# A change to a kernel

A Trainium2 kernel in Tile. Each change is traced through the code before it is run; then its result is given, and at the end why.

## The inputs

From the reference program:

~~~python
D_MODEL = 1024
BATCH = 1
SEQ = 1024
DEPTH = 2
N_META = 16
NORM_EPS = 1e-6
SSM_D_INNER = 2 * D_MODEL
SSM_HEAD_DIM = 64
SSM_HEADS = SSM_D_INNER // SSM_HEAD_DIM
SSM_GROUPS = 4
SSM_HEADS_PER_GROUP = SSM_HEADS // SSM_GROUPS
SSM_STATE = 128
SSM_CONV = 4
SSM_CHUNK = 256
SSM_CONV_DIM = SSM_D_INNER + 2 * SSM_GROUPS * SSM_STATE
SSM_IN_DIM = SSM_D_INNER + SSM_CONV_DIM + SSM_HEADS
SB_HEAD_DIM = 64
SB_HEADS = D_MODEL // SB_HEAD_DIM
SB_WIDTH = SB_HEADS * SB_HEAD_DIM
SB_Q_BLOCK = 128
D_FF = 256 * ((8 * D_MODEL // 3 + 255) // 256)
FFN_CONV = 3
kernel_name = 'hybrid_ssd_stickbreaking_yoco'
_drawn_inputs = setup_inputs
def setup_inputs(seed: int = 0) -> dict:
    key = jax.random.key(seed)
    ks = jax.random.split(key, 32)
    n_a = DEPTH // 2
    n_b = DEPTH - n_a
    f32 = jnp.float32
    def nrm(k, shape, scale):
        return jax.random.normal(k, shape, f32) * scale
    def gain(k, shape):
        return 1.0 + 0.02 * jax.random.normal(k, shape, f32)
    dt0 = jnp.exp(jax.random.uniform(ks[6], (n_a, SSM_HEADS), f32, np.log(1e-3), np.log(1e-1)))
    dt_bias = dt0 + jnp.log(-jnp.expm1(-dt0))
    return {
        'x': jax.random.normal(ks[0], (BATCH, SEQ, D_MODEL), f32),
        'meta_tokens': nrm(ks[1], (N_META, D_MODEL), 1.0),
        'ssd_norm': gain(ks[2], (n_a, D_MODEL)),
        'ssd_w_in': nrm(ks[3], (n_a, D_MODEL, SSM_IN_DIM), D_MODEL ** -0.5),
        'ssd_conv_w': nrm(ks[4], (n_a, SSM_CONV, SSM_CONV_DIM), SSM_CONV ** -0.5),
        'ssd_conv_b': nrm(ks[5], (n_a, SSM_CONV_DIM), 0.02),
        'ssd_dt_bias': dt_bias,
        'ssd_a_log': jnp.log(jax.random.uniform(ks[7], (n_a, SSM_HEADS), f32, 1.0, 16.0)),
        'ssd_d_skip': jax.random.uniform(ks[8], (n_a, SSM_HEADS), f32, 0.5, 1.5),
        'ssd_gate_norm': gain(ks[9], (n_a, SSM_D_INNER)),
        'ssd_w_out': nrm(ks[10], (n_a, SSM_D_INNER, D_MODEL), SSM_D_INNER ** -0.5),
        'kv_norm': gain(ks[11], (D_MODEL,)),
        'w_kv': nrm(ks[12], (D_MODEL, 2 * SB_WIDTH), D_MODEL ** -0.5),
        'sb_norm': gain(ks[13], (n_b, D_MODEL)),
        'sb_w_q': nrm(ks[14], (n_b, D_MODEL, SB_WIDTH), D_MODEL ** -0.5),
        'sb_w_o': nrm(ks[15], (n_b, SB_WIDTH, D_MODEL), SB_WIDTH ** -0.5),
        'ffn_norm': gain(ks[16], (DEPTH, D_MODEL)),
        'ffn_w_up': nrm(ks[17], (DEPTH, D_MODEL, 2 * D_FF), D_MODEL ** -0.5),
        'ffn_conv_w': nrm(ks[18], (DEPTH, FFN_CONV, 2 * D_FF), FFN_CONV ** -0.5),
        'ffn_conv_b': nrm(ks[19], (DEPTH, 2 * D_FF), 0.02),
        'ffn_w_down': nrm(ks[20], (DEPTH, D_FF, D_MODEL), D_FF ** -0.5),
        'final_norm': gain(ks[21], (D_MODEL,)),
    }
def setup_inputs(seed=0):
    import zlib
    import numpy as np
    out = dict(_drawn_inputs(seed))
    spreads = {}
    factors = {'ssd_gate_norm': 3.409,
     'kv_norm': 6.223,
     'sb_norm': 8.0,
     'ffn_norm': 3.678,
     'ffn_conv_b': 3.706,
     'final_norm': 2.754}
    for name, (base, spread) in spreads.items():
        noise = np.random.default_rng([zlib.crc32(name.encode()), seed]).standard_normal(out[name].shape)
        drawn = base * np.exp(spread * noise) if base else spread * noise
        out[name] = jnp.asarray(drawn.astype(out[name].dtype))
    for name, factor in factors.items():
        out[name] = (out[name] * factor).astype(out[name].dtype)
    return out
~~~

## The kernel

This version passes the check below.

~~~python
from contextlib import ExitStack
import concourse.bass as bass
import concourse.tile as tile
from concourse import mybir
from concourse._compat import with_exitstack
F32 = mybir.dt.float32
F32R = mybir.dt.float32r
AF = mybir.ActivationFunctionType
ALU = mybir.AluOpType
P = 128
D = 1024
KD = D // P
META = 16
SEQ = 1024
L = META + SEQ
EPS = 1e-6
CB = 116
CH = [(c * CB, min(CB, L - c * CB)) for c in range(9)]
TT = [(0, 348), (348, 348), (696, 344)]
TW = 352
HALO = 4
GROUPS = 4
GH = 8
HEADS = GROUPS * GH
DI = 2048
ST = 128
FF = 2816
KF = FF // P
PAIRS = 8
SCALE = 0.125
NEG = -1.0e30
_PAR = {}
_n = 0
for _name, _w in (
    ("ssd_norm", KD), ("ffn_norm0", KD), ("ffn_norm1", KD), ("kv_norm", KD), ("sb_norm", KD), ("final_norm", KD),
    ("gate_norm", 16), ("ssd_conv_b", 24), ("ssd_conv_w", 24 * 4),
    ("ffn_conv_b0", 44), ("ffn_conv_b1", 44), ("ffn_conv_w0", 44 * 3), ("ffn_conv_w1", 44 * 3),
):
    _PAR[_name] = (_n, _w)
    _n += _w
NPAR = _n
class Trunk:
    def __init__(self, ctx, tc, a):
        self.tc, self.nc, self.a = tc, tc.nc, a
        nc = self.nc
        self.cp = ctx.enter_context(tc.tile_pool(name="cp", bufs=1))
        self.tp = ctx.enter_context(tc.tile_pool(name="tp", bufs=84))
        self.up = ctx.enter_context(tc.tile_pool(name="up", bufs=8))
        self.wp = ctx.enter_context(tc.tile_pool(name="wp", bufs=3))
        self.mp = ctx.enter_context(tc.tile_pool(name="mp", bufs=4, space=bass.MemoryType.PSUM))
        self.sp = ctx.enter_context(tc.tile_pool(name="sp", bufs=4, space=bass.MemoryType.PSUM))
        self.dp = ctx.enter_context(tc.tile_pool(name="dp", bufs=1, space=bass.MemoryType.DRAM))
        self.n = 0
        self.consts()
    def nm(self, s):
        self.n += 1
        return f"{s}_{self.n}"
    def T(self, s, dt=F32):
        return self.tp.tile([P, TW], dt, tag="T", name=self.nm(s))
    def tmp(self, s):
        return self.up.tile([P, TW], F32, tag="U", name=self.nm(s))
    def mm(self, s="mm"):
        return self.mp.tile([P, 512], F32, tag="mm", name=self.nm(s))
    def sm(self, s="sm"):
        return self.sp.tile([P, 512], F32, tag="sm", name=self.nm(s))
    def par(self, name, i=0, w=1):
        o, _ = _PAR[name]
        return self.params[:, o + i : o + i + w]
    def consts(self):
        nc, cp = self.nc, self.cp
        self.params = cp.tile([P, NPAR], F32, tag="params", name="params")
        nc.gpsimd.dma_start(self.params, self.a["params"])
        self.ident = cp.tile([P, P], F32, tag="ident", name="ident")
        nc.gpsimd.memset(self.ident, 0.0)
        nc.gpsimd.affine_select(out=self.ident, in_=self.ident, compare_op=ALU.not_equal, fill=1.0, base=0,
                                pattern=[[-1, P]], channel_multiplier=1)
        self.mean_d = cp.tile([P, P], F32, tag="mean_d", name="mean_d")
        nc.vector.memset(self.mean_d, 1.0 / D)
        self.mean_g = cp.tile([P, P], F32, tag="mean_g", name="mean_g")
        nc.vector.memset(self.mean_g, GROUPS / DI)
        self.one = cp.tile([P, 1], F32, tag="one", name="one")
        nc.vector.memset(self.one, 1.0)
        self.zero = cp.tile([P, HALO], F32, tag="zero", name="zero")
        nc.vector.memset(self.zero, 0.0)
        self.dmask = cp.tile([P, CB], F32, tag="dmask", name="dmask")
        nc.gpsimd.memset(self.dmask, 0.0)
        nc.gpsimd.affine_select(out=self.dmask, in_=self.dmask, compare_op=ALU.is_ge, fill=NEG, base=0,
                                pattern=[[1, CB]], channel_multiplier=-1)
        self.seen = cp.tile([P, CB], F32, tag="seen", name="seen")
        nc.gpsimd.memset(self.seen, 1.0)
        nc.gpsimd.affine_select(out=self.seen, in_=self.seen, compare_op=ALU.is_gt, fill=0.0, base=0,
                                pattern=[[-1, CB]], channel_multiplier=1)
        self.unseen = cp.tile([P, CB], F32, tag="unseen", name="unseen")
        nc.gpsimd.memset(self.unseen, 0.0)
        nc.gpsimd.affine_select(out=self.unseen, in_=self.unseen, compare_op=ALU.is_gt, fill=1.0, base=0,
                                pattern=[[-1, CB]], channel_multiplier=1)
    def load_w(self, src, n, gain=None, pool=None, tags=("wh", "wl"), bufs=None):
        nc = self.nc
        pool = pool or self.wp
        w32 = self.wp.tile([P, 1024], F32, tag="w32", name=self.nm("w32"))
        nc.sync.dma_start(w32[:, :n], src)
        if gain is not None:
            v = w32[:, :n].rearrange("p (k c) -> p k c", k=KD)
            g = gain.unsqueeze(2).to_broadcast([P, KD, n // KD])
            nc.gpsimd.tensor_tensor(v, v, g, op=ALU.mult)
        wh = pool.tile([P, 1024], F32R, tag=tags[0], name=self.nm("wh"))
        wl = pool.tile([P, 1024], F32R, tag=tags[1], name=self.nm("wl"))
        nc.scalar.activation(wh[:, :n], w32[:, :n], AF.Copy)
        nc.vector.tensor_tensor(wl[:, :n], w32[:, :n], wh[:, :n].bitcast(F32), op=ALU.subtract)
        return wh, wl
    def mm3(self, out, wh, wl, uh, ul, first, last):
        mm = self.nc.tensor.matmul
        mm(out, wh, uh, start=first, stop=False)
        mm(out, wh, ul, start=False, stop=False)
        mm(out, wl, uh, start=False, stop=last)
    def split(self, t, n, s):
        nc = self.nc
        hi, lo = self.T(s + "h", F32R), self.T(s + "l", F32R)
        nc.scalar.activation(hi[:, :n], t[:, :n], AF.Copy)
        nc.vector.tensor_tensor(lo[:, :n], t[:, :n], hi[:, :n].bitcast(F32), op=ALU.subtract)
        return hi, lo
    def rstd(self, acc, n, mean):
        nc = self.nc
        ps = self.sm("ms")
        nc.tensor.matmul(ps[:, :n], mean, acc[:, :n], start=True, stop=True)
        y, b = self.tmp("y"), acc
        nc.scalar.activation(y[:, :n], ps[:, :n], AF.Ln)
        nc.scalar.activation(y[:, :n], y[:, :n], AF.Exp, scale=-0.5)
        nc.vector.tensor_tensor(b[:, :n], y[:, :n], y[:, :n], op=ALU.mult)
        nc.vector.tensor_tensor(b[:, :n], b[:, :n], ps[:, :n], op=ALU.mult)
        nc.vector.tensor_scalar(b[:, :n], b[:, :n], -0.5, 1.5, op0=ALU.mult, op1=ALU.add)
        nc.vector.tensor_tensor(y[:, :n], y[:, :n], b[:, :n], op=ALU.mult)
        return y
    def square_sum(self, tiles, n, width):
        nc = self.nc
        acc = None
        for i, t in enumerate(tiles):
            q = self.tmp("sq")
            nc.scalar.activation(q[:, :n], t[:, :n], AF.Square)
            if i == 0:
                acc = q
            elif i == 1:
                nc.vector.scalar_tensor_tensor(acc[:, :n], acc[:, :n], EPS * width / P, q[:, :n], op0=ALU.add, op1=ALU.add)
            else:
                nc.vector.tensor_tensor(acc[:, :n], acc[:, :n], q[:, :n], op=ALU.add)
        return acc
    def norm(self, h, j, gain, prev, halo=True):
        nc = self.nc
        n = TT[j][1]
        r = self.rstd(self.square_sum([h[k][j] for k in range(KD)], n, D), n, self.mean_d)
        out = []
        for k in range(KD):
            u = self.tmp("u")
            if gain is None:
                nc.vector.tensor_tensor(u[:, :n], h[k][j][:, :n], r[:, :n], op=ALU.mult)
            else:
                nc.vector.scalar_tensor_tensor(u[:, :n], h[k][j][:, :n], self.par(gain, k), r[:, :n], op0=ALU.mult, op1=ALU.mult)
            hi, lo = self.T("uh", F32R), self.T("ul", F32R)
            if halo:
                for t, i in ((hi, 0), (lo, 1)):
                    src = self.zero if j == 0 else prev[k][i][:, TT[j - 1][1] : TT[j - 1][1] + HALO].bitcast(F32)
                    nc.scalar.activation(t[:, :HALO], src, AF.Copy)
            nc.scalar.activation(hi[:, HALO : HALO + n], u[:, :n], AF.Copy)
            nc.vector.tensor_tensor(lo[:, HALO : HALO + n], u[:, :n], hi[:, HALO : HALO + n].bitcast(F32), op=ALU.subtract)
            out.append((hi, lo))
        return out
    def project(self, w, u, j, halo, m=P, kb=KD):
        n = TT[j][1]
        ps = self.mm()
        o, e = HALO - halo, HALO + n
        for k in range(kb):
            hi, lo = u[j][k]
            self.mm3(ps[:m, : halo + n], w[0][:, k * m : k * m + m], w[1][:, k * m : k * m + m], hi[:, o:e], lo[:, o:e], k == 0, k == kb - 1)
        return ps
    def conv(self, ps, out, n, taps, halo, wcol, bcol):
        nc = self.nc
        o = halo - taps + 1
        nc.scalar.activation(out, ps[:, o : o + n], AF.Identity, scale=wcol(0), bias=bcol)
        for i in range(1, taps):
            nc.vector.scalar_tensor_tensor(out, ps[:, o + i : o + i + n], wcol(i), out, op0=ALU.mult, op1=ALU.add)
    def load_x(self, pool):
        nc, a = self.nc, self.a
        h = [[None] * 3 for _ in range(KD)]
        for j in range(3):
            xs = []
            for c in range(3 * j, 3 * j + 3):
                t0, n = CH[c]
                xt = pool.tile([P, 1024], F32, tag="D", name=self.nm("xin"))
                if c == 0:
                    nc.sync.dma_start(xt[:META, :], a["meta"])
                    nc.scalar.dma_start(xt[META:n, :], a["x"][: n - META, :])
                else:
                    (nc.sync if c % 2 else nc.scalar).dma_start(xt[:n, :], a["x"][t0 - META : t0 - META + n, :])
                xs.append(xt)
            for k in range(KD):
                ps = self.mm("xT")
                for i in range(3):
                    n = CH[3 * j + i][1]
                    nc.tensor.transpose(ps[:, i * CB : i * CB + n], xs[i][:n, k * P : k * P + P], self.ident[:n, :n])
                t = self.T("h")
                n = TT[j][1]
                if k % 2:
                    nc.scalar.activation(t[:, :n], ps[:, :n], AF.Copy)
                else:
                    nc.vector.tensor_copy(t[:, :n], ps[:, :n])
                h[k][j] = t
        return h
    def spill(self, tiles, name, js=range(3)):
        d = self.dp.tile([len(tiles), P, L], F32, tag=name, name=name)
        for j in js:
            self.spill_tile(tiles, d, j)
        return d
    def spill_tile(self, tiles, d, j):
        t0, n = TT[j]
        for k in range(len(tiles)):
            self.nc.gpsimd.dma_start(d[k, :, t0 : t0 + n], tiles[k][j][:, :n])
    def fetch(self, d, k, j, s):
        t0, n = TT[j]
        t = self.T(s)
        self.nc.sync.dma_start(t[:, :n], d[k, :, t0 : t0 + n])
        return t
    def accumulate(self, h, f, j, w, ks):
        n = TT[j][1]
        ps = self.mm("acc")
        for i, (wt, (hi, lo)) in enumerate(ks):
            wh, wl = w(i, f)
            self.mm3(ps[:, :n], wh, wl, hi[:, :n], lo[:, :n], i == 0, i == len(ks) - 1)
        self.nc.vector.tensor_tensor(h[f][j][:, :n], h[f][j][:, :n], ps[:, :n], op=ALU.add)
    def dt_rows(self, u, pool):
        nc, cp, a = self.nc, self.cp, self.a
        H = HEADS
        w = self.load_w(a["w_dt"], KD * H)
        def row(s):
            return pool.tile([P, 1044], F32, tag=s, name=self.nm(s), bufs=1)
        v, e, s, q = row("rv"), row("re"), row("rs"), row("rq")
        for j in range(3):
            t0, n = TT[j]
            ps = self.project(w, u, j, 0, m=H)
            nc.scalar.activation(v[:H, t0 : t0 + n], ps[:H, :n], AF.Identity, bias=self.dtb)
        R = slice(0, H), slice(0, L)
        tt, stt, ts = nc.vector.tensor_tensor, nc.vector.scalar_tensor_tensor, nc.vector.tensor_scalar
        stt(e[R], v[R], -1.0, v[R], op0=ALU.mult, op1=ALU.min)
        nc.scalar.activation(e[R], e[R], AF.Exp)
        ts(q[R], e[R], 2.0, None, op0=ALU.add)
        nc.vector.reciprocal(q[R], q[R])
        tt(s[R], e[R], q[R], op=ALU.mult)
        tt(e[R], s[R], s[R], op=ALU.mult)
        ts(q[R], e[R], 1.0 / 17.0, None, op0=ALU.mult)
        for c in (15, 13, 11, 9, 7, 5, 3):
            stt(q[R], q[R], 1.0 / c, e[R], op0=ALU.add, op1=ALU.mult)
        stt(q[R], q[R], 1.0, s[R], op0=ALU.add, op1=ALU.mult)
        ts(q[R], q[R], 2.0, None, op0=ALU.mult)
        stt(v[R], v[R], 0.0, q[R], op0=ALU.max, op1=ALU.add)
        ts(e[R], v[R], self.aneg, None, op0=ALU.mult)
        nc.gpsimd.memset(q[R], 1.0)
        nc.gpsimd.memset(q[:H, 0:L:CB], 0.0)
        nc.vector.tensor_tensor_scan(s[R], q[R], e[R], 0.0, ALU.mult, ALU.add)
        nc.scalar.activation(e[R], s[R], AF.Exp)
        nb = 8 * CB
        end = s[:H, CB - 1 : nb : CB].unsqueeze(2).to_broadcast([H, 8, CB])
        tt(q[:H, :nb].rearrange("h (c l) -> h c l", c=8), end, s[:H, :nb].rearrange("h (c l) -> h c l", c=8), op=ALU.subtract)
        nt = L - nb
        tt(q[:H, nb:L], s[:H, L - 1 : L].to_broadcast([H, nt]), s[:H, nb:L], op=ALU.subtract)
        nc.scalar.activation(q[R], q[R], AF.Exp)
        tt(q[R], q[R], v[R], op=ALU.mult)
        last = pool.tile([H, 8], F32, tag="rlast", name="rlast", bufs=1)
        nc.vector.tensor_copy(last, e[:H, CB - 1 : nb : CB])
        self.acs_d = self.dp.tile([H, L], F32, tag="acs_d", name="acs_d")
        self.ea_d = self.dp.tile([H, L], F32, tag="ea_d", name="ea_d")
        cd_d = self.dp.tile([H, 8], F32, tag="cd_d", name="cd_d")
        nc.gpsimd.dma_start(self.acs_d, s[R])
        nc.gpsimd.dma_start(self.ea_d, e[R])
        nc.gpsimd.dma_start(cd_d, last)
        self.cd = cp.tile([P, H, 8], F32, tag="cd", name="cd")
        nc.gpsimd.dma_start(self.cd, cd_d.unsqueeze(0).to_broadcast([P, H, 8]))
        self.cols = cp.tile([P, 9, 3, H], F32, tag="cols", name="cols")
        for c, (t0, n) in enumerate(CH):
            ps = self.sm("cols")
            for i, src in enumerate((v, s, q)):
                nc.tensor.transpose(ps[:n, i * H : i * H + H], src[:H, t0 : t0 + n], self.ident[:H, :H])
            nc.vector.tensor_copy(self.cols[:n, c].rearrange("p i h -> p (i h)"), ps[:n, : 3 * H])
    def in_block(self, u, col, cv):
        nc = self.nc
        w = self.load_w(self.a["w_in"][col // P], D)
        out = []
        for j in range(3):
            n = TT[j][1]
            ps = self.project(w, u, j, HALO)
            t = self.T("xbc")
            self.conv(ps, t[:, :n], n, 4, HALO, lambda i: self.par("ssd_conv_w", cv * 4 + i), self.par("ssd_conv_b", cv))
            nc.scalar.activation(t[:, :n], t[:, :n], AF.Silu)
            out.append(t)
        return out
    def in_group(self, u, g):
        x = [self.in_block(u, DI + (4 * g + q) * P, 4 * g + q) for q in range(4)]
        b = self.in_block(u, 2 * DI + g * P, 16 + g)
        c = self.in_block(u, 2 * DI + (GROUPS + g) * P, 20 + g)
        return x, b, c
    def ssd(self, g, x, bt, ct, pool):
        nc = self.nc
        h0 = GH * g
        tt = nc.vector.tensor_tensor
        state = None
        for c, (t0, n) in enumerate(CH):
            j, o = c // 3, (c % 3) * CB
            e = o + n
            dk = pool.tile([P, 1024], F32, tag="D", name=self.nm("D"))
            dk = dk[:n, : GH * n].rearrange("p (h l) -> p h l", h=GH)
            nc.sync.dma_start(dk, self.acs_d[h0 : h0 + GH, t0 : t0 + n].unsqueeze(0).to_broadcast([n, GH, n]))
            acs = self.cols[:n, c, 1, h0 : h0 + GH]
            for i in range(GH):
                nc.vector.scalar_tensor_tensor(dk[:, i, :], dk[:, i, :], acs[:, i : i + 1], self.dmask[:n, :n], op0=ALU.subtract, op1=ALU.min)
            nc.scalar.activation(dk, dk, AF.Exp)
            pcb = self.sm("cb")
            nc.tensor.matmul(pcb[:n, :n], bt[j][:, o:e], ct[j][:, o:e], start=True, stop=True)
            tt(dk, dk, pcb[:n, :n].unsqueeze(1).to_broadcast([n, GH, n]), op=ALU.mult)
            if c:
                ce = pool.tile([P, GH * CB], F32, tag="E", name=self.nm("E"), bufs=2)
                ce = ce[:, : GH * n].rearrange("p (h l) -> p h l", h=GH)
                nc.sync.dma_start(ce, self.ea_d[h0 : h0 + GH, t0 : t0 + n].unsqueeze(0).to_broadcast([P, GH, n]))
                nc.gpsimd.tensor_tensor(ce, ce, ct[j][:, o:e].unsqueeze(1).to_broadcast([P, GH, n]), op=ALU.mult)
            px = self.sm("px")
            for q in range(4):
                nc.tensor.transpose(px[:n, q * P : q * P + P], x[q][j][:, o:e], self.ident)
            px = px[:n].rearrange("p (h d) -> p h d", h=GH)
            xdt = pool.tile([P, GH, 64], F32, tag="xdt", name=self.nm("xdt"), bufs=2)
            tt(xdt[:n], px, self.cols[:n, c, 0, h0 : h0 + GH].unsqueeze(2).to_broadcast([n, GH, 64]), op=ALU.mult)
            py = self.sm("y")
            for i in range(GH):
                q, r = i // 2, 64 * (i % 2)
                y = py[r : r + 64, q * CB : q * CB + n]
                nc.tensor.matmul(y, xdt[:n, i, :], dk[:, i, :], start=True, stop=c == 0)
                if c:
                    nc.tensor.matmul(y, state[:, i, :], ce[:, i, :], start=False, stop=True)
            if c < 8:
                xde = pool.tile([P, GH, 64], F32, tag="xde", name=self.nm("xde"), bufs=2)
                tt(xde[:n], px, self.cols[:n, c, 2, h0 : h0 + GH].unsqueeze(2).to_broadcast([n, GH, 64]), op=ALU.mult)
                pb = self.sm("pb")
                nc.tensor.transpose(pb[:n, :P], bt[j][:, o:e], self.ident)
                bk = pool.tile([P, P], F32, tag="bk", name=self.nm("bk"), bufs=2)
                nc.scalar.activation(bk[:n], pb[:n, :P], AF.Copy)
                ps = self.sm("S")
                nc.tensor.matmul(ps, bk[:n], xde[:n].rearrange("p h d -> p (h d)"), start=True, stop=True)
                new = pool.tile([P, GH, 64], F32, tag="state", name=self.nm("state"), bufs=2)
                psv = ps.rearrange("p (h d) -> p h d", h=GH)
                if c == 0:
                    nc.scalar.activation(new, psv, AF.Copy)
                else:
                    tt(new, state, self.cd[:, h0 : h0 + GH, c].unsqueeze(2).to_broadcast([P, GH, 64]), op=ALU.mult)
                    tt(new, new, psv, op=ALU.add)
                state = new
            for q in range(4):
                nc.vector.scalar_tensor_tensor(x[q][j][:, o:e], x[q][j][:, o:e], self.dskip[:, 4 * g + q : 4 * g + q + 1],
                                               py[:, q * CB : q * CB + n], op0=ALU.mult, op1=ALU.add)
    def gate(self, u, g, x):
        nc = self.nc
        tt = nc.vector.tensor_tensor
        acc = [None] * 3
        for q in range(4):
            w = self.load_w(self.a["w_in"][4 * g + q], D)
            for j in range(3):
                n = TT[j][1]
                ps = self.project(w, u, j, 0)
                z = self.tmp("z")
                nc.scalar.activation(z[:, :n], ps[:, :n], AF.Silu)
                xq = x[q][j]
                tt(xq[:, :n], xq[:, :n], z[:, :n], op=ALU.mult)
                nc.scalar.activation(z[:, :n], xq[:, :n], AF.Square)
                if q == 0:
                    acc[j] = z
                elif q == 1:
                    nc.vector.scalar_tensor_tensor(acc[j][:, :n], acc[j][:, :n], EPS * (DI // GROUPS) / P, z[:, :n], op0=ALU.add, op1=ALU.add)
                else:
                    tt(acc[j][:, :n], acc[j][:, :n], z[:, :n], op=ALU.add)
        for j in range(3):
            n = TT[j][1]
            r = self.rstd(acc[j], n, self.mean_g)
            for q in range(4):
                nc.vector.scalar_tensor_tensor(x[q][j][:, :n], x[q][j][:, :n], self.par("gate_norm", 4 * g + q), r[:, :n], op0=ALU.mult, op1=ALU.mult)
    def mixer(self, pool, fpool):
        nc, cp, a = self.nc, self.cp, self.a
        self.dtb = cp.tile([HEADS, 1], F32, tag="dtb", name="dtb")
        nc.gpsimd.dma_start(self.dtb, a["dt_bias"])
        self.aneg = cp.tile([HEADS, 1], F32, tag="aneg", name="aneg")
        nc.gpsimd.dma_start(self.aneg, a["a_log"])
        nc.scalar.activation(self.aneg, self.aneg, AF.Exp)
        nc.vector.tensor_scalar(self.aneg, self.aneg, -1.0, None, op0=ALU.mult)
        self.dskip = cp.tile([P, 16], F32, tag="dskip", name="dskip")
        for i in range(2):
            nc.gpsimd.dma_start(self.dskip[64 * i : 64 * i + 64, :], a["d_skip"][i].unsqueeze(0).to_broadcast([64, 16]))
        with self.tc.tile_pool(name="start", bufs=3) as pool:
            h = self.load_x(pool)
            u = []
            for j in range(3):
                u.append(self.norm(h, j, "ssd_norm", u[-1] if j else None))
            hd = self.spill(h, "h0_d")
            self.dt_rows(u, pool)
        with self.tc.tile_pool(name="ssd", bufs=3) as pool:
            ys, yd = [None] * 4, [None] * 4
            xbc = self.in_group(u, 0)
            for g in range(GROUPS):
                self.ssd(g, *xbc, pool)
                ys[g] = xbc[0]
                if g < 3:
                    xbc = self.in_group(u, g + 1)
                self.gate(u, g, ys[g])
                if g < 2:
                    yd[g] = self.spill(ys[g], f"y{g}_d")
        return hd, ys, yd
    def out_proj(self, hd, ys, yd, fpool):
        a = self.a
        h = [[None] * 3 for _ in range(KD)]
        for g in range(3):
            ops = [[None] * 4 for _ in range(3)]
            for j in range(3):
                for q in range(4):
                    t = self.fetch(yd[g], q, j, "y") if yd[g] is not None else ys[g][q][j]
                    ops[j][q] = self.split(t, TT[j][1], "y")
            for f in range(KD):
                w = self.load_w(a["w_out_f"][g, f], 4 * P)
                for j in range(3):
                    if g == 0:
                        h[f][j] = self.fetch(hd, f, j, "h")
                    self.accumulate(h, f, j, lambda i, f: (w[0][:, i * P : i * P + P], w[1][:, i * P : i * P + P]),
                                    [(None, ops[j][q]) for q in range(4)])
        ops = [[self.split(ys[3][q][j], TT[j][1], "y") for q in range(4)] for j in range(3)]
        u = []
        for half in range(2):
            ws = [self.load_wd(a["w_out"][12 + 2 * half + i], fpool) for i in range(2)]
            for j in range(3):
                for f in range(KD):
                    self.accumulate(h, f, j, lambda i, f: (ws[i][0][:, f * P : f * P + P], ws[i][1][:, f * P : f * P + P]),
                                    [(None, ops[j][2 * half + i]) for i in range(2)])
                if half == 1:
                    u.append(self.norm(h, j, "ffn_norm0", u[-1] if j else None))
        return h, u
    def load_wd(self, src, fpool):
        return self.load_w(src, D, pool=fpool, tags=("wdh", "wdl"))
    def ffn(self, layer, h, u, fpool, after):
        nc, a = self.nc, self.a
        cw, cb = f"ffn_conv_w{layer}", f"ffn_conv_b{layer}"
        res = []
        for s in range(KF // 2):
            gv = []
            for b in (2 * s, 2 * s + 1):
                wg = self.load_w(a["w_up"][layer, b], D)
                wv = self.load_w(a["w_up"][layer, KF + b], D)
                tiles = []
                for j in range(3):
                    n = TT[j][1]
                    pg = self.project(wg, u, j, 2)
                    tg = self.tmp("g")
                    self.conv(pg, tg[:, :n], n, 3, 2, lambda i: self.par(cw, b * 3 + i), self.par(cb, b))
                    nc.scalar.activation(tg[:, :n], tg[:, :n], AF.Silu)
                    pv = self.project(wv, u, j, 2)
                    tv = self.tmp("v")
                    self.conv(pv, tv[:, :n], n, 3, 2, lambda i: self.par(cw, (KF + b) * 3 + i), self.par(cb, KF + b))
                    nc.vector.tensor_tensor(tg[:, :n], tg[:, :n], tv[:, :n], op=ALU.mult)
                    hi = self.T("gh", F32R)
                    lo = fpool.tile([P, TW], F32R, tag="gl", name=self.nm("gl"), bufs=8)
                    nc.scalar.activation(hi[:, :n], tg[:, :n], AF.Copy)
                    nc.vector.tensor_tensor(lo[:, :n], tg[:, :n], hi[:, :n].bitcast(F32), op=ALU.subtract)
                    tiles.append((hi, lo))
                gv.append(tiles)
            ws = [self.load_wd(a["w_down"][layer, 2 * s + i], fpool) for i in range(2)]
            for j in range(3):
                for f in range(KD):
                    self.accumulate(h, f, j, lambda i, f: (ws[i][0][:, f * P : f * P + P], ws[i][1][:, f * P : f * P + P]),
                                    [(None, gv[i][j]) for i in range(2)])
                if s == KF // 2 - 1:
                    res.append(after(j, res))
        return res
    def qkv(self, u, p, pool):
        nc, a = self.nc, self.a
        sub = ALU.subtract
        kv = self.par("kv_norm", 0, KD)
        w = self.load_w(a["w_kv"][p], D, gain=kv)
        ks = [[], []]
        for j in range(3):
            n = TT[j][1]
            ps = self.project(w, u, j, 0)
            for i in range(2):
                t = self.T("k", F32R)
                r, s = slice(64 * i, 64 * i + 64), slice(64 - 64 * i, 128 - 64 * i)
                nc.scalar.activation(t[r, :n], ps[r, :n], AF.Copy)
                nc.vector.tensor_tensor(t[s, :n], ps[r, :n], t[r, :n].bitcast(F32), op=sub)
                ks[i].append(t)
        w = self.load_w(a["w_q"][p], D, gain=self.par("sb_norm", 0, KD))
        q = []
        for j in range(3):
            n = TT[j][1]
            ps = self.project(w, u, j, 0)
            t = self.T("q")
            nc.scalar.activation(t[:, :n], ps[:, :n], AF.Copy)
            q.append(t)
        w = self.load_w(a["w_kv"][PAIRS + p], D, gain=kv)
        v = pool.tile([P, 9, P], F32, tag="v", name=self.nm("v"), bufs=2)
        for j in range(3):
            n = TT[j][1]
            ps = self.project(w, u, j, 0)
            t = self.tmp("v")
            nc.vector.tensor_copy(t[:, :n], ps[:, :n])
            pv = self.sm("pv")
            for i in range(3):
                c = 3 * j + i
                m = CH[c][1]
                nc.tensor.transpose(pv[:m, i * P : i * P + P], t[:, i * CB : i * CB + m], self.ident)
            if j < 2:
                nc.vector.tensor_copy(v[:CB, 3 * j : 3 * j + 3].rearrange("p c d -> p (c d)"), pv[:CB, : 3 * P])
            else:
                nc.vector.tensor_copy(v[:CB, 6:8].rearrange("p c d -> p (c d)"), pv[:CB, : 2 * P])
                nc.vector.tensor_copy(v[: CH[8][1], 8], pv[: CH[8][1], 2 * P : 3 * P])
        return ks, q, v
    def attend(self, ks, q, v, pool):
        nc = self.nc
        tt = nc.vector.tensor_tensor
        out = []
        for i, (t0, nt) in enumerate(CH):
            j, o = i // 3, (i % 3) * CB
            S = t0 + nt
            if i % 3 == 0:
                out.append(self.T("o"))
            wts = []
            for a in range(2):
                r = slice(64 * a, 64 * a + 64)
                qs = pool.tile([P, 2, CB], F32R, tag="qs", name=self.nm("qs"), bufs=4)
                qt = q[j][r, o : o + nt]
                nc.scalar.activation(qs[0:64, 0, :nt], qt, AF.Copy)
                nc.scalar.activation(qs[64:128, 0, :nt], qt, AF.Copy)
                tt(qs[0:64, 1, :nt], qt, qs[r, 0, :nt].bitcast(F32), op=ALU.subtract)
                tt(qs[64:128, 1, :nt], qt, qs[r, 0, :nt].bitcast(F32), op=ALU.subtract)
                kp = pool.tile([P, L + 1], F32, tag="kp", name=self.nm("kp"), bufs=2)
                bt = pool.tile([P, L], F32, tag="bt", name=self.nm("bt"), bufs=2)
                nc.gpsimd.memset(kp[:nt, S : S + 1], 1.0)
                for jj in range(j + 1):
                    s0 = TT[jj][0]
                    m = min(TT[jj][1], S - s0)
                    ps = self.mm("lg")
                    nc.tensor.matmul(ps[:nt, :m], qs[:, 0, :nt], ks[a][jj][:, :m], start=True, stop=False)
                    nc.tensor.matmul(ps[:nt, :m], qs[:, 1, :nt], ks[a][jj][:, :m], start=False, stop=True)
                    nc.scalar.activation(kp[:nt, s0 : s0 + m], ps[:nt, :m], AF.Sigmoid, scale=-SCALE)
                    nc.scalar.activation(bt[:nt, s0 : s0 + m], ps[:nt, :m], AF.Sigmoid, scale=SCALE)
                tt(kp[:nt, t0:S], kp[:nt, t0:S], self.unseen[:nt, :nt], op=ALU.max)
                tt(bt[:nt, t0:S], bt[:nt, t0:S], self.seen[:nt, :nt], op=ALU.min)
                rev = kp[:nt, 0:S][:, ::-1]
                nc.vector.tensor_tensor_scan(rev, rev, self.one[:nt].to_broadcast([nt, S]), 1.0, ALU.mult, ALU.mult)
                tt(bt[:nt, :S], bt[:nt, :S], kp[:nt, 1 : S + 1], op=ALU.mult)
                wts.append(bt)
            po = self.sm("po")
            for c0 in range(0, i + 1, 4):
                cs = range(c0, min(c0 + 4, i + 1))
                wt = []
                for a in range(2):
                    pt = self.sm("wT")
                    for c in cs:
                        s0, ns = CH[c]
                        nc.tensor.transpose(pt[:ns, (c - c0) * CB : (c - c0) * CB + nt], wts[a][:nt, s0 : s0 + ns], self.ident[:nt, :nt])
                    t = pool.tile([P, 4, CB], F32, tag="wt", name=self.nm("wt"), bufs=3)
                    ns = CH[cs[-1]][1] if len(cs) == 1 else CB
                    src = pt[:ns, : len(cs) * CB].rearrange("p (c t) -> p c t", t=CB)[:, :, :nt]
                    if a:
                        nc.vector.tensor_copy(t[:ns, : len(cs), :nt], src)
                    else:
                        nc.scalar.activation(t[:ns, : len(cs), :nt], src, AF.Copy)
                    wt.append(t)
                for c in cs:
                    ns = CH[c][1]
                    for a in range(2):
                        nc.tensor.matmul(po[64 * a : 64 * a + 64, :nt], v[:ns, c, 64 * a : 64 * a + 64], wt[a][:ns, c - c0, :nt],
                                         start=c == 0, stop=c == i)
            nc.scalar.activation(out[j][:, o : o + nt], po[:, :nt], AF.Copy)
        return out
    def attention(self, u, pool):
        outs = []
        cur = self.qkv(u, 0, pool)
        for p in range(PAIRS):
            outs.append(self.attend(*cur, pool))
            if p + 1 < PAIRS:
                cur = self.qkv(u, p + 1, pool)
        return outs
    def o_proj(self, hd, outs):
        a = self.a
        h = [[None] * 3 for _ in range(KD)]
        ops = [[None] * PAIRS for _ in range(3)]
        first = PAIRS - 2
        for p in range(first):
            for j in range(3):
                ops[j][p] = self.split(outs[p][j], TT[j][1], "o")
        for f in range(KD):
            w = self.load_w(a["w_o_f"][f], first * P)
            for j in range(3):
                h[f][j] = self.fetch(hd, f, j, "h")
                self.accumulate(h, f, j, lambda i, f: (w[0][:, i * P : i * P + P], w[1][:, i * P : i * P + P]),
                                [(None, ops[j][p]) for p in range(first)])
        for p in range(first, PAIRS):
            for j in range(3):
                ops[j][p] = self.split(outs[p][j], TT[j][1], "o")
        ws = [self.load_w(a["w_o"][first + i], D) for i in range(2)]
        u = []
        for j in range(3):
            for f in range(KD):
                self.accumulate(h, f, j, lambda i, f: (ws[i][0][:, f * P : f * P + P], ws[i][1][:, f * P : f * P + P]),
                                [(None, ops[j][first + i]) for i in range(2)])
            u.append(self.norm(h, j, "ffn_norm1", u[-1] if j else None))
        return h, u
    def finish(self, h, j):
        nc, out = self.nc, self.a["out"]
        n = TT[j][1]
        r = self.rstd(self.square_sum([h[k][j] for k in range(KD)], n, D), n, self.mean_d)
        for k in range(KD):
            t = h[k][j]
            nc.vector.scalar_tensor_tensor(t[:, :n], t[:, :n], self.par("final_norm", k), r[:, :n], op0=ALU.mult, op1=ALU.mult)
        for i in range(3):
            c = 3 * j + i
            t0, m = CH[c]
            y = self.wp.tile([P, 1024], F32, tag="w32", name=self.nm("y"))
            for b in range(2):
                ps = self.sm("fin")
                for k in range(4):
                    nc.tensor.transpose(ps[:m, k * P : k * P + P], h[4 * b + k][j][:, i * CB : i * CB + m], self.ident)
                if b:
                    nc.scalar.activation(y[:m, 512:], ps[:m], AF.Copy)
                else:
                    nc.vector.tensor_copy(y[:m, :512], ps[:m])
            s = META if c == 0 else 0
            nc.sync.dma_start(out[t0 + s - META : t0 + m - META, :], y[s:m, :])
    def run(self):
        tc = self.tc
        hd, ys, yd = self.mixer(None, None)
        with tc.tile_pool(name="ff0", bufs=3) as fpool:
            h, u = self.out_proj(hd, ys, yd, fpool)
            h1 = self.dp.tile([KD, P, L], F32, tag="h1_d", name="h1_d")
            def to_attention(j, res):
                u = self.norm(h, j, None, None, halo=False)
                self.spill_tile(h, h1, j)
                return u
            u = self.ffn(0, h, u, fpool, to_attention)
        with tc.tile_pool(name="att", bufs=2) as pool:
            outs = self.attention(u, pool)
        with tc.tile_pool(name="ff1", bufs=3) as fpool:
            h, u = self.o_proj(h1, outs)
            self.ffn(1, h, u, fpool, lambda j, res: self.finish(h, j))
@with_exitstack
def trunk_kernel(ctx: ExitStack, tc: tile.TileContext, a):
    Trunk(ctx, tc, a).run()
def _layout(i):
    import numpy as np
    def cols(v):
        return np.ascontiguousarray(v.reshape(-1, P).T)
    def conv(w):
        return np.ascontiguousarray(w.reshape(w.shape[0], -1, P).transpose(2, 1, 0)).reshape(P, -1)
    def blocks(w):
        k, f = w.shape
        return np.ascontiguousarray(w.reshape(k // P, P, f // P, P).transpose(2, 1, 0, 3)).reshape(f // P, P, -1)
    w_in = i["ssd_w_in"][0]
    w_out = i["ssd_w_out"][0]
    w_o = i["sb_w_o"][0]
    params = np.concatenate([
        cols(i["ssd_norm"][0]), cols(i["ffn_norm"][0]), cols(i["ffn_norm"][1]), cols(i["kv_norm"]), cols(i["sb_norm"][0]),
        cols(i["final_norm"]), cols(i["ssd_gate_norm"][0]), cols(i["ssd_conv_b"][0]), conv(i["ssd_conv_w"][0]),
        cols(i["ffn_conv_b"][0]), cols(i["ffn_conv_b"][1]), conv(i["ffn_conv_w"][0]), conv(i["ffn_conv_w"][1]),
    ], axis=1)
    c = np.ascontiguousarray
    return {
        "x": c(i["x"][0]),
        "meta": c(i["meta_tokens"]),
        "params": c(params),
        "w_in": blocks(w_in[:, : 2 * DI + 2 * GROUPS * ST]) if False else blocks(w_in[:, : w_in.shape[1] - HEADS]),
        "w_dt": c(w_in[:, -HEADS:].reshape(KD, P, HEADS).transpose(1, 0, 2)).reshape(P, -1),
        "dt_bias": c(i["ssd_dt_bias"][0][:, None]),
        "a_log": c(i["ssd_a_log"][0][:, None]),
        "d_skip": c(i["ssd_d_skip"][0].reshape(16, 2).T),
        "w_out_f": c(w_out[: 12 * P].reshape(3, 4, P, KD, P).transpose(0, 3, 2, 1, 4)).reshape(3, KD, P, -1),
        "w_out": c(w_out.reshape(16, P, D)),
        "w_kv": blocks(i["w_kv"]),
        "w_q": blocks(i["sb_w_q"][0]),
        "w_o_f": c(w_o[: 6 * P].reshape(6, P, KD, P).transpose(2, 1, 0, 3)).reshape(KD, P, -1),
        "w_o": c(w_o.reshape(8, P, D)),
        "w_up": c(np.stack([blocks(i["ffn_w_up"][0]), blocks(i["ffn_w_up"][1])])),
        "w_down": c(i["ffn_w_down"].reshape(2, KF, P, D)),
    }
def kernel(**inputs):
    import numpy as np
    import concourse.bacc as bacc
    from concourse.bass_utils import run_bass_kernel_spmd
    arrays = _layout({k: np.asarray(v) for k, v in inputs.items()})
    nc = bacc.Bacc("TRN2", target_bir_lowering=False, num_devices=1)
    a = {k: nc.dram_tensor(f"in_{k}", v.shape, mybir.dt.from_np(v.dtype), kind="ExternalInput").ap() for k, v in arrays.items()}
    a["out"] = nc.dram_tensor("out_0", (SEQ, D), F32, kind="ExternalOutput").ap()
    with tile.TileContext(nc) as tc:
        trunk_kernel(tc, a)
    r = run_bass_kernel_spmd(nc, [{f"in_{k}": v for k, v in arrays.items()}], core_ids=[0])
    return r.results[0]["out_0"].reshape(1, SEQ, D)
~~~

## The check

Each version is built for the chip and then run in the instruction-level simulator with its race detector on. The run must end, and the outputs must be finite and agree with the reference within bounds. A version can fail by a data race, a semaphore race, a deadlock, NaN or inf, wrong values, a read of memory that it has not written, or a refusal by the build. The simulator fills memory that was never written with NaN and refuses most reads of bytes that still belong to an earlier tile. Tile gives a tile its slot at its first write; tiles of one tag take their slots in the order in which the code first writes them, while other ready work may be reordered; a deadlock over slots is found when the kernel is built. The race detector takes semaphore waits and drains, with what follows from them, as order. Queue order serves between TensorE's matmuls and transposes, except in the row-tile case below; on another engine it does not order a compute instruction's write after an earlier compute instruction's read, whatever the distance. It also counts as data races, when nothing orders them, two engines on one PSUM bank and 32-partition quadrant, reads included; two matmuls from different row tiles of one tiling mode into one bank and quadrant; and two Pool instructions in which different Q7 cores both read or both write the same 16 partitions, the cores being counted from each operand's start partition. A wait on an engine's compute instruction covers its earlier compute instructions. Most reads of SBUF or PSUM bytes last written under another tensor's name are refused, padding included.

## Change 1, to the kernel above

~~~diff
--- before.py
+++ after.py
@@ -28,7 +28,6 @@
 KF = FF // P
 PAIRS = 8
 SCALE = 0.125
-NEG = -1.0e30
 _PAR = {}
 _n = 0
 for _name, _w in (
@@ -82,9 +81,9 @@
         nc.vector.memset(self.one, 1.0)
         self.zero = cp.tile([P, HALO], F32, tag="zero", name="zero")
         nc.vector.memset(self.zero, 0.0)
-        self.dmask = cp.tile([P, CB], F32, tag="dmask", name="dmask")
-        nc.gpsimd.memset(self.dmask, 0.0)
-        nc.gpsimd.affine_select(out=self.dmask, in_=self.dmask, compare_op=ALU.is_ge, fill=NEG, base=0,
+        self.past = cp.tile([P, CB], F32, tag="past", name="past")
+        nc.gpsimd.memset(self.past, 1.0)
+        nc.gpsimd.affine_select(out=self.past, in_=self.past, compare_op=ALU.is_ge, fill=0.0, base=0,
                                 pattern=[[1, CB]], channel_multiplier=-1)
         self.seen = cp.tile([P, CB], F32, tag="seen", name="seen")
         nc.gpsimd.memset(self.seen, 1.0)
@@ -106,7 +105,7 @@
         wh = pool.tile([P, 1024], F32R, tag=tags[0], name=self.nm("wh"))
         wl = pool.tile([P, 1024], F32R, tag=tags[1], name=self.nm("wl"))
         nc.scalar.activation(wh[:, :n], w32[:, :n], AF.Copy)
-        nc.vector.tensor_tensor(wl[:, :n], w32[:, :n], wh[:, :n].bitcast(F32), op=ALU.subtract)
+        nc.gpsimd.tensor_tensor(wl[:, :n], w32[:, :n], wh[:, :n].bitcast(F32), op=ALU.subtract)
         return wh, wl
     def mm3(self, out, wh, wl, uh, ul, first, last):
         mm = self.nc.tensor.matmul
@@ -262,7 +261,6 @@
         nt = L - nb
         tt(q[:H, nb:L], s[:H, L - 1 : L].to_broadcast([H, nt]), s[:H, nb:L], op=ALU.subtract)
         nc.scalar.activation(q[R], q[R], AF.Exp)
-        tt(q[R], q[R], v[R], op=ALU.mult)
         last = pool.tile([H, 8], F32, tag="rlast", name="rlast", bufs=1)
         nc.vector.tensor_copy(last, e[:H, CB - 1 : nb : CB])
         self.acs_d = self.dp.tile([H, L], F32, tag="acs_d", name="acs_d")
@@ -308,12 +306,13 @@
             dk = dk[:n, : GH * n].rearrange("p (h l) -> p h l", h=GH)
             nc.sync.dma_start(dk, self.acs_d[h0 : h0 + GH, t0 : t0 + n].unsqueeze(0).to_broadcast([n, GH, n]))
             acs = self.cols[:n, c, 1, h0 : h0 + GH]
-            for i in range(GH):
-                nc.vector.scalar_tensor_tensor(dk[:, i, :], dk[:, i, :], acs[:, i : i + 1], self.dmask[:n, :n], op0=ALU.subtract, op1=ALU.min)
+            nc.gpsimd.tensor_tensor(dk, dk, acs.unsqueeze(2).to_broadcast([n, GH, n]), op=ALU.subtract)
             nc.scalar.activation(dk, dk, AF.Exp)
             pcb = self.sm("cb")
             nc.tensor.matmul(pcb[:n, :n], bt[j][:, o:e], ct[j][:, o:e], start=True, stop=True)
-            tt(dk, dk, pcb[:n, :n].unsqueeze(1).to_broadcast([n, GH, n]), op=ALU.mult)
+            cbm = pool.tile([P, CB], F32, tag="cbm", name=self.nm("cbm"), bufs=2)
+            tt(cbm[:n, :n], pcb[:n, :n], self.past[:n, :n], op=ALU.mult)
+            nc.vector.scalar_tensor_tensor(dk, dk, 1.0, cbm[:n, :n].unsqueeze(1).to_broadcast([n, GH, n]), op0=ALU.min, op1=ALU.mult)
             if c:
                 ce = pool.tile([P, GH * CB], F32, tag="E", name=self.nm("E"), bufs=2)
                 ce = ce[:, : GH * n].rearrange("p (h l) -> p h l", h=GH)
@@ -334,7 +333,7 @@
                     nc.tensor.matmul(y, state[:, i, :], ce[:, i, :], start=False, stop=True)
             if c < 8:
                 xde = pool.tile([P, GH, 64], F32, tag="xde", name=self.nm("xde"), bufs=2)
-                tt(xde[:n], px, self.cols[:n, c, 2, h0 : h0 + GH].unsqueeze(2).to_broadcast([n, GH, 64]), op=ALU.mult)
+                nc.gpsimd.tensor_tensor(xde[:n], xdt[:n], self.cols[:n, c, 2, h0 : h0 + GH].unsqueeze(2).to_broadcast([n, GH, 64]), op=ALU.mult)
                 pb = self.sm("pb")
                 nc.tensor.transpose(pb[:n, :P], bt[j][:, o:e], self.ident)
                 bk = pool.tile([P, P], F32, tag="bk", name=self.nm("bk"), bufs=2)
@@ -346,7 +345,7 @@
                 if c == 0:
                     nc.scalar.activation(new, psv, AF.Copy)
                 else:
-                    tt(new, state, self.cd[:, h0 : h0 + GH, c].unsqueeze(2).to_broadcast([P, GH, 64]), op=ALU.mult)
+                    nc.gpsimd.tensor_tensor(new, state, self.cd[:, h0 : h0 + GH, c].unsqueeze(2).to_broadcast([P, GH, 64]), op=ALU.mult)
                     tt(new, new, psv, op=ALU.add)
                 state = new
             for q in range(4):
~~~

### Trace

1. Hunks in order.
 - `NEG` is removed.
 - In `consts`, the tile `dmask` (0 / -1e30) becomes `past` (1 / 0), [128, 116], still in pool `cp`.
 - In `load_w`, the subtraction that writes `wl` moves from Vector to Pool.
 - In `dt_rows`, `tt(q[R], q[R], v[R], op=ALU.mult)` is dropped, which changes slot 2 of `cols`.
 - In `ssd`, eight masked Vector subtractions become one unmasked Pool subtraction on `dk`. A new tag `cbm` (2 buffers of 464 bytes) holds C·B times `past`, and one `scalar_tensor_tensor` applies min 1.0 and then the product.
 - `xde` becomes a Pool product of `xdt` and `cols` slot 2, instead of a Vector read of `px` in PSUM.
 - `state * cd` moves to Pool.

2. Names. Does anything still read `NEG` or `dmask`? Their only uses were the `consts` fill and the removed loop. `past` is fully written by the memset, then filtered with `pattern=[[1, CB]], channel_multiplier=-1`, so column l of partition s stays 1.0 where l - s >= 0. Partition 0 is all ones, partition 1 has a zero in column 0, and partition 115 keeps only column 115. That is the causal triangle the old mask gave, with rows s and columns l. Closed.

3. `wl` on Pool. Its operands are `w32`, `wh` and `wl`, all in SBUF and all starting at partition 0, so Q7 core k takes the same 16 partitions in each. With a gain, the preceding Pool product rewrites `w32`. The Scalar copy waits on it, and the Pool subtraction needs that copy's `wh`, so the chain is ordered. The result is one fp32 subtraction written as F32R, the output dtype used before. The exact-integer rule for Pool adds does not apply to these dtypes. Closed.

4. Dropping `q *= v`. `q` is now exp(end - s), and `cols[..., 2, :]` holds that. The old `xde` was px · (exp(end-s)·dt). The new one is `xdt` · exp(end-s), and `xdt` is px · `cols[..., 0, :]`, which is px · dt. The two are equal up to rounding. Slot 0 is transposed from `v`, which is still dt after `stt(v[R], v[R], 0.0, q[R], ...)`. No other code reads slot 2. For c = 8, `if c < 8` skips `xde`. Closed.

5. Pool operands in `ssd`. `dk`, `acs`, `xdt[:n]`, `xde[:n]`, `state`, `new` and `cd` are all SBUF tiles starting at partition 0. Does Pool touch PSUM? The PSUM tile `px` is no longer read for `xde`, and `tt(new, new, psv, op=ALU.add)` stays on Vector. For c = 0, n = 116 and the broadcast `[116, 8, 116]` of `acs` repeats a column. For c = 8, n = 112 and the view is `[112, 8, 112]`. All indices stay inside. Rows `:n` of `xdt` are written by Vector before Pool reads them. For c = 1, `new` is the second `state` slot, and `state` was written by Scalar at c = 0. At c = 2 the first slot returns after its readers, which Tile orders. Closed for legality and for race.

6. `cbm`. `tt(cbm[:n, :n], pcb[:n, :n], self.past[:n, :n])` has one PSUM input, which Vector allows. The following instruction reads exactly `[:n, :n]` of `cbm`, so columns 112..115 at c = 8 are not read. Its inputs are both in SBUF from partition 0, so they share a quadrant. The patterns have two free dimensions, `[8, n]`, with a step of 0 for the broadcast. The immediate 1.0 is fp32. Closed.

7. Space per partition, padded to 32 bytes.
 - `cp`: 2144+512+1024+64+1440+64+64+1024+3456 = 9792.
 - `tp`: 84·1408 = 118272.
 - `up`: 11264.
 - `wp`: 9·4096 = 36864.
 - Standing total: 176192.
 - `ssd`: 12288+7424+4096+4096+1024+4096 = 33024, plus `cbm` 960 = 33984.
 - Sum: 210176, against about 208 KiB. It fits by about 2,600. The untouched attention pool (8384+8320+3712+5568+9216 = 35200) reaches 211392, so it remains the larger.

8. Slots. `cbm` lives for two Vector instructions with 2 buffers. `xdt` gains a reader in the same iteration, before the c+1 write. `px` is freed earlier than before. No tile is held across a request that needs its own release. Closed.

9. Values of `dk` before the clamp. Previously the masked half became -1e30 and Exp gave 0. Now it is acs[l] - acs[s] for l < s. `acs` is a falling sum of -A·dt, so the difference is positive. How large is it? A = exp(`a_log`) is uniform in 1..16. dt = softplus(bias + z), where bias inverts dt0, log-uniform in 1e-3..1e-1. z comes from a normalised row times weights of scale D^-0.5, so z has spread about 1 (gain near 1). For a head with dt0 = 0.08 and A = 12, mean dt is about 0.12, and 115 steps give about 12·0.12·115 = 166. fp32 exp overflows above about 88.7. The threshold is A·dt0 near 0.48. About one head in eight meets it, so about four of the 32 heads are expected to, and the chance of none is a few percent.

10. What follows the overflow? `nc.scalar.activation(dk, dk, AF.Exp)` writes +inf at l = 0, s = 115 of such a head. The Trainium skill page on ScalarE describes a special result for +inf inputs and a high-saturation range for large ones, and calls exp "overflows far positive". Next, `op0=ALU.min` with 1.0 turns inf into 1.0, and `cbm` is an exact 0 there, so the product is 0 and not NaN. For l >= s the exponential is at most 1, so min changes nothing. The final outputs would stay finite and right. The clamp closes the arithmetic, but it does not remove the inf written into `dk` by the preceding instruction.

11. Correction to the weight of step 10: the fault is not a wrong result but an intermediate inf in SBUF, written by Scalar and read by Vector. Whether a run is stopped by it depends on whether the simulator tests each instruction's values. The printed check asks for finite outputs, while its list of failures also names NaN or inf. By that class an overflowed `dk` may be a failure.

12. Weighing. Masks, algebra, slots, Pool operands and space all close. The one open place is the unmasked Exp. It overflows in group and chunk tiles for heads with large A·dt0 on any schedule, and it is neutralised only one instruction later. The forecast is a stop on inf at the `dk` Exp. The remaining chance is that intermediates are not tested, in which case `min` with 1.0 carries the kernel to right values.

Verdict before the run: it produces NaN or inf (chance of passing: 42 in 100).

### Result

The version produced NaN or inf.

~~~text
NonfiniteError: dt.float32@D_431_2819_set:[[1024, 116], [1, 928]]_acted has 1253 nonfinite elements, 1.163978894173603%
~~~

## Trying a fix

Steps 9 to 11 found this fault. `D_431` is a `dk` tile: 116 partitions by 928 = 8·116 elements make 107648, of which 1253 are the printed 1.16398%. The repair must bound the exponent at zero before `AF.Exp`; bounding the result comes too late.

~~~diff
--- before.py
+++ after.py
@@ -308,4 +308,5 @@
             acs = self.cols[:n, c, 1, h0 : h0 + GH]
             nc.gpsimd.tensor_tensor(dk, dk, acs.unsqueeze(2).to_broadcast([n, GH, n]), op=ALU.subtract)
+            nc.vector.tensor_scalar(dk, dk, 0.0, None, op0=ALU.min)
             nc.scalar.activation(dk, dk, AF.Exp)
             pcb = self.sm("cb")
~~~

Every exponent is now at most 0, so `AF.Exp` stays near or below 1, and `past` still zeroes the rows with l < s. Where l >= s the difference is already non-positive, so no wanted value changes. The added Vector instruction works in place in SBUF: no tile, slot or byte is added, and the space total stays. The later Pool products for `xde` and `state` remain the unproven part, but their operands start at partition 0. Chance of passing: 91 in 100.

The patched version passed the check.

The run confirms that with the exponent bounded the whole changed kernel, its Pool products and `cbm` included, meets the check; the patched version was not run on a chip. The patch cures the fault: the overflow no longer arises. It keeps every hunk and adds one Vector pass over `dk`. The later `op0=ALU.min` with 1.0 can now act on rounding at most. No hunk was tested alone. Zero is a sufficient bound, not a necessary one as the try's "must" has it: by the arithmetic any bound from zero up that keeps Exp finite would do, since the minimum with 1.0 and `past` still follow. `past` zeroes the elements with l < s, not whole rows.

## Why change 1 failed

The message shows that the nonfinite values which this activation wrote stopped the run, whatever a later instruction would have made of them. Before the change, the minimum with `dmask` put -1e30 wherever l < s ahead of Exp, so no positive difference from the masked side reached it. By the code's arithmetic a chip would likely be unharmed: inf becomes 1.0, then meets an exact 0 (not run).

The trace in hindsight. The forecast was right. Steps 9 and 10 decided it and hold: the unmasked half is positive, and Exp overflows before `op0=ALU.min` acts. Step 11 left open whether single instructions are tested for inf; the first run settles that for this activation, since the `_acted` tile itself was refused. The space and slot counts of steps 7 and 8 agree with the pass of the patched version, which adds no tile. Step 10's claim that the outputs would stay right without the bound has not been run.

To carry over. When a causal mask is moved from before an exponential to after it, work out from the inputs' real ranges whether the exponential can overflow on the masked side, and if it can, bound the exponent first: a later clamp or zero acts only after the inf has been written, and this simulator tests that intermediate.
